# A change to a kernel

A Trainium2 kernel in raw Bass. Each change is traced through the code before it is run; then its result is given, and at the end why.

## The inputs

From the reference program:

~~~python
D_MODEL = 1024
BATCH = 1
SEQ = 256
DEPTH = 2
HEAD_DIM = 64
HGRN_WIDTH = D_MODEL // 4
HGRN_HEADS = HGRN_WIDTH // HEAD_DIM
HGRN_KEY_DIM = HEAD_DIM
HGRN_VAL_DIM = HEAD_DIM
HGRN_KEY_WIDTH = HGRN_HEADS * HGRN_KEY_DIM
HGRN_CHUNK = 64
ATTN_WIDTH = 3 * D_MODEL // 8
ATTN_HEADS = ATTN_WIDTH // HEAD_DIM
DILATED_PAIRS = ((128, 1), (512, 4), (2048, 16))
ATTN_BLOCK = 128
NUM_BUCKETS = 32
MAX_DISTANCE = 2048
SSM_WIDTH = D_MODEL - HGRN_WIDTH - ATTN_WIDTH
SSM_HEADS = SSM_WIDTH // HEAD_DIM
SSM_GROUPS = 2
SSM_STATE = 128
SSM_CONV = 4
SSM_CHUNK = 64
SSM_CONV_CH = SSM_WIDTH + 2 * SSM_GROUPS * SSM_STATE
MIX_WIDTH = HGRN_WIDTH + ATTN_WIDTH + SSM_WIDTH
IN_SIZES = (HGRN_KEY_WIDTH, HGRN_KEY_WIDTH, HGRN_WIDTH, HGRN_WIDTH, ATTN_WIDTH, ATTN_WIDTH, ATTN_WIDTH, SSM_WIDTH, SSM_CONV_CH, SSM_HEADS)
IN_COLS = 2 * HGRN_KEY_WIDTH + 2 * HGRN_WIDTH + 3 * ATTN_WIDTH + SSM_WIDTH + SSM_CONV_CH + SSM_HEADS
PEER_HEADS = 8
PEER_NKEYS = 128
PEER_DKEY = 128
def setup_inputs(seed=0):
    out = dict(first_inputs(seed))
    for name, value in second_inputs(seed + 1).items():
        if name != "x":
            out[name + "_2"] = value
    return out
def setup_inputs(seed=0):
    import zlib
    import numpy as np
    out = dict(_drawn_inputs(seed))
    spreads = {}
    factors = {'hgrn_norm_w': 5.056,
     'q_norm_w': 8.0,
     'k_norm_w': 8.0,
     'rel_bias': 2.783,
     'ssm_d': 4.402,
     'ffn_norm_w': 8.0,
     'ret_gn_2': 8.0,
     'sg_ln_2': 8.0,
     'norm_xa_2': 8.0,
     'norm_mem_2': 8.0,
     'norm_ffn_2': 3.745,
     'final_norm_2': 2.852}
    for name, (base, spread) in spreads.items():
        noise = np.random.default_rng([zlib.crc32(name.encode()), seed]).standard_normal(out[name].shape)
        drawn = base * np.exp(spread * noise) if base else spread * noise
        out[name] = jnp.asarray(drawn.astype(out[name].dtype))
    for name, factor in factors.items():
        out[name] = (out[name] * factor).astype(out[name].dtype)
    return out
~~~

## The kernel

This version passes the check below. Parts that the changes do not touch are left out, as marked.

~~~python
from collections import defaultdict
from contextlib import ExitStack, contextmanager
import numpy as np
import concourse.bass as bass
from concourse import mybir
ALU = mybir.AluOpType
ACT = mybir.ActivationFunctionType
AX = mybir.AxisListType
F32 = mybir.dt.float32
F32R = mybir.dt.float32r
U32 = mybir.dt.uint32
P = 128
# ... lines 13 to 21 left out
HG_HEADS, AT_HEADS, SS_HEADS = 4, 6, 6
HG_W, AT_W, SS_W = HG_HEADS * HEAD, AT_HEADS * HEAD, SS_HEADS * HEAD
# ... lines 24 to 28 left out
REL = T + P - 1
# ... lines 30 to 130 left out
N_COMMON = 3 * P + 16
N_HYBRID_CONST = 2 * (T + P) + REL + len(MASKED) * P
# ... lines 133 to 135 left out
    def __init__(self, before=None):
# ... lines 137 to 142 left out
    def count(self, name=None, stream=None):
        counted = stream or self.own_name
        self.counts[counted] += 1
        if name:
            name = self.named(name)
            assert name not in self.steps.marks, name
            self.steps.marks[name] = (counted, [(loop, base[counted]) for loop, _, base in self.path],
                                      self.counts[counted])
        return self.steps.semaphores[counted], 16 if stream else 1
# ... lines 152 to 180 left out
        mine = {name: i for name, i, _ in self.path}
# ... lines 182 to 198 left out
    def at(self, name, back=0):
        if self.steps.known is None:
            return self.steps.semaphores["dma_start"], 1
        marks = self.steps.known.marks
        if self.named(name) in marks:
            return self.value(*marks[self.named(name)], back)
        last = [f"{name}@hybrid{DEPTH - 1}"]
        return self.value(*marks[next(k for k in (name, *last) if k in marks)], back)
    def mine(self, lag=0):
        loops = [(loop, base[self.own_name]) for loop, _, base in self.path]
        return self.value(self.own_name, loops, self.counts[self.own_name] - lag)
def constants():
# ... lines 211 to 226 left out
    dist = np.maximum(T - 1 - np.arange(REL), 0)
# ... lines 228 to 231 left out
    hybrid[0:BUCKETS, 2 * (T + P):2 * (T + P) + REL] = np.arange(BUCKETS)[:, None] == bucket[None]
    t = np.arange(P)[None]
    for n, span in enumerate(MASKED):
        at = 2 * (T + P) + REL + n * P
# ... lines 236 to 239 left out
        at = h * (T + P)
# ... lines 241 to 243 left out
    at = 4 * (T + P)
# ... lines 245 to 250 left out
def build(nc, dram, out, steps):
    ctx = ExitStack()
    with ctx:
# ... lines 254 to 259 left out
        with nc.sbuf_tensor("h_t", [P, KD, T], F32) as HT:
            pass
        HT_LO = sb("h_t_lo", [P, KD, T], F32R)
        with nc.sbuf_tensor("ring_lo", [P, RAW_SLOTS, CHUNK_SIZE], F32R) as RAW_LO:
# ... lines 264 to 266 left out
        COMMON = sb("common_sb", [P, N_COMMON])
        with nc.sbuf_tensor("hot_second0", [P, GROUP, 2, P], F32R) as HOT2_EVEN:
            pass
        with nc.sbuf_tensor("h_t_expert", [P, KD, T], F32R) as HT_EXPERT:
            pass
        PHASE = sb("phase_sb", [P, max(N_PHASE_CONST, KD * T)])
        HPAR = sb("hybrid_params", [P, N_HYBRID])
        LB = sb("lower", [P, 16])
        STAT = sb("stat", [P, 128])
        with nc.sbuf_tensor("one_hot", [P, 3072], F32) as ONE:
            pass
        with nc.sbuf_tensor("hot_first", [P, 2, GROUP, P], F32R) as HOT1, \
                nc.sbuf_tensor("hot_mask", [P, GROUP, P], F32) as MASK:
            pass
        with nc.sbuf_tensor("out_hi", [P, OUT_SLOTS, D], F32R) as OUT_HI:
# ... lines 282 to 288 left out
        with nc.sbuf_tensor("out_lo", [P, OUT_SLOTS, D], F32R) as OUT_LO:
# ... lines 290 to 292 left out
        with nc.sbuf_tensor("arena", [P, 32768], F32) as ARENA:
# ... lines 294 to 306 left out
        with nc.sbuf_tensor("held_lo", [P, HELD, 512], F32R) as HELD_LO:
# ... lines 308 to 310 left out
        with nc.sbuf_tensor("hk_t", [P, 2, T], F32) as HK, nc.sbuf_tensor("gate_parts", [P, T, 2], F32R) as PARTS, \
                nc.sbuf_tensor("late_b", [P, 2, GROUP * 64], F32) as LATE_B:
            pass
        with nc.sbuf_tensor("held_hi", [P, HELD_SLOTS, 512], F32R) as HELD_HI:
            pass
        HT_HI = sb("h_t_hi", [P, KD, T], F32R)
        PS = ctx.enter_context(nc.psum_tensor("ps", [P, 8, 512], F32))
        IDENT, FLIP = COMMON[:, 0:P], COMMON[:, P:2 * P]
        IOTA, IOTA16 = COMMON[:, 2 * P:3 * P], COMMON[:, 3 * P:3 * P + 16]
        bias_rows = nc.dram_tensor("bias_rows", [AT_HEADS, REL], F32, kind="Internal").ap()
# ... lines 321 to 332 left out
        SCR = split(SCR_, "p (t d) -> p t d", t=TT)
# ... lines 334 to 338 left out
        (SCORE, PT, XDT, XSK, SZ), mix_at = carve(score_at, AT_HEADS * (T + P), AT_HEADS * 3 * P, *[TT * SS_W] * 3)
        PT = split(PT, "p (h k t) -> p h k t", h=AT_HEADS, k=3)
        XDT, XSK, SZ = (split(a, "p (t n) -> p t n", t=TT) for a in (XDT, XSK, SZ))
        decayed, end = carve(score_at + AT_HEADS * (T + P), *[2 * T] * 8)
# ... lines 343 to 346 left out
        (MIX, BIAS, DT, DC, CD, HANK, QKT, SUM, RISE, GRAM, CROSS, RESET), _ = carve(
            mix_at, TT * D, AT_HEADS * (T + P), 6 * T, T, TT * 64, AT_HEADS * T, 6 * T, 2 * T, 2 * T, 4 * T, 2 * T, 2 * T)
# ... lines 349 to 351 left out
        HANK = split(HANK, "p (h i) -> p h i", h=AT_HEADS)
        QKT = split(QKT, "p (c t) -> p c t", c=6)
        SCORE1, BIAS1 = (split(a[:, 0:AT_HEADS * T], "p (h s) -> p h s", h=AT_HEADS) for a in (SCORE, BIAS))
        SCORE0, BIAS0 = (split(a[:, AT_HEADS * T:], "p (h s) -> p h s", h=AT_HEADS) for a in (SCORE, BIAS))
# ... lines 356 to 370 left out
        HKR = ONE[:, 0:TT * 3 * P].rearrange("p (t c n) -> p t c n", t=TT, c=3)
# ... lines 372 to 376 left out
        WSM, VN, YC = (ONE[:, n * 512:(n + 1) * 512] for n in range(3))
# ... lines 378 to 421 left out
        def front_high(a, j, *ns):
            for n in ns:
# ... lines 424 to 427 left out
                a.e.activation(front_hi(j, n), RAW[:, 4 * (j % 2) + n, :], ACT.Copy).then_inc(*a.count(f"h{j}c{n}_hi"))
# ... lines 429 to 457 left out
                                            start=n == 0 and c % 2 == 0 and kc == 0 and i == 0,
                                            stop=n == 3 and kc == 1 and i == 2, skip_group_check=True)
                m.then_inc(*pe.count(f"h{j}c{n}_mm"))
            pe.mark(f"h{j}_mm")
        def peer_block(sp, which, b, slot, l, name=None):
            n = 2 * D
            if which == "down":
                ap = bass.AP(tensor=dram["peer_down"].tensor, offset=l * (NKEYS * NKEYS * D) + b * (2 * P * D),
                             ap=[[D, P], [P * D, 2], [1, D]])
                view = RING[:, slot, 0:n].rearrange("p (j n) -> p j n", j=2)
            else:
                ap = bass.AP(tensor=dram["peer_up"].tensor, offset=l * (NKEYS * NKEYS * D) + b * (2 * D),
                             ap=[[NKEYS * D, P], [1, n]])
                view = RING[:, slot, n:2 * n]
            sp.e.dma_start(view, ap).then_inc(*sp.count(name, f"dma_{which}{slot}"))
        def early_gates(s):
            return ARENA[:, s * FEW * 64:(s + 1) * FEW * 64].rearrange("p (j n) -> p j n", j=FEW)
        def late_stage(n):
            return (LATE_A, LATE_B)[n // 2 % 2][:, n % 2, :]
        def late_of(s):
            return late_stage(s // 2)[:, s % 2 * FEW * 64:(s % 2 + 1) * FEW * 64].rearrange("p (j n) -> p j n", j=FEW)
        def gate_sums(s, part, late):
            bank = GATE_BANKS[s % 3]
            sums = PS[:, bank:bank + 2, :].rearrange("p b (j i n) -> p (b j) i n", i=2, n=P)
            return sums[:, :, part, late * 64:(late + 1) * 64]
        def raw(which, slot):
            return RING[:, slot, 0:2 * D] if which == "down" else RING[:, slot, 2 * D:4 * D]
        def act_bank(b):
            return b if b < 2 else 4 + b % 2
        def act_of(b):
            return ARENA[:, GATES + 512 * b:GATES + 512 * (b + 1)]
        def out_slot(b, j):
            return (2 * SPLIT.index(b) + j) % OUT_SLOTS
        def out_slot_free(b, j):
            n = 2 * SPLIT.index(b) + j - OUT_SLOTS
            return f"out_mm{SPLIT[n // 2]}{n % 2}"
        def held_slot(b):
# ... lines 495 to 501 stand in the diff
                a.e.activation(SCR[:, t, :], src[:, t, :], ACT.Square, accum_out=STAT[:, 48 + t:49 + t]) \
                    .then_inc(*a.count(f"{tag}_sq{t}"))
            a.e.wait_ge(*a.at(f"{tag}_ms"))
            a.e.activation(STAT[:, 52:54], STAT[:, 50:52], ACT.Sqrt).then_inc(*a.count(f"{tag}_sd"))
        def norm_vector(v, tag, src):
            v.e.wait_ge(*v.at(f"{tag}_sq1"))
            v.e.tensor_scalar(STAT[:, 50:52], STAT[:, 48:50], 1.0 / D, EPS, ALU.mult, ALU.add) \
                .then_inc(*v.count(f"{tag}_ms"))
            v.e.wait_ge(*v.at(f"{tag}_sd"))
            v.e.reciprocal(STAT[:, 54:56], STAT[:, 52:54]).then_inc(*v.count())
            v.e.wait_ge(*v.mine())
            for t in range(TT):
                v.e.tensor_scalar(SCR[:, t, :], src[:, t, :], STAT[:, 54 + t:55 + t], None, ALU.mult) \
                    .then_inc(*v.count(f"{tag}_xn{t}"))
        def spin(pe, n, bank):
            for _ in range(n):
                pe.e.matmul(PS[:, bank, 0:T], IDENT, COMMON[:, 0:T], start=True, stop=True)
        def turn_tensor(pe, tag, src, nk, ready, free=(), turns=0):
            for name in free:
                pe.e.wait_ge(*pe.at(name))
            spin(pe, turns, 7)
            for t in range(TT):
                pe.e.wait_ge(*pe.at(ready[t]))
                for k0 in range(0, nk, 4):
                    kn = min(4, nk - k0)
                    for k in range(k0, k0 + kn):
                        m = pe.e.transpose(PS[:, 4 + 2 * t + k0 // 4, (k - k0) * P:(k - k0 + 1) * P],
                                           src[:, t, k * P:(k + 1) * P], IDENT)
                    m.then_inc(*pe.count(f"{tag}_t{t}{k0 // 4}"))
        def turn_vector(v, tag, dst, nk, weight):
            for t in range(TT):
                for k0 in range(0, nk, 4):
                    kn = min(4, nk - k0)
                    v.e.wait_ge(*v.at(f"{tag}_t{t}{k0 // 4}"))
                    src = PS[:, 4 + 2 * t + k0 // 4, 0:kn * P].rearrange("p (k n) -> p k n", k=kn)
                    to = dst[:, k0:k0 + kn, t * P:(t + 1) * P]
                    name = f"{tag}_done" if t == TT - 1 and k0 + 4 >= nk else None
# ... lines 539 to 581 left out
        def hybrid_pool(p):
            for l in p.layers("hybrid", DEPTH):
                p.e.wait_ge(*p.at("hybrid_start"))
                p.e.wait_ge(*p.mine())
                p.e.tensor_tensor(LB[:, 15:16], COMMON[:, 0:1], COMMON[:, 0:1], ALU.add).then_inc(*p.count())
# ... lines 587 to 591 left out
                p.e.wait_ge(*p.at("bias_out"))
                p.e.dma_start(HANK, bass.AP(tensor=bias_rows.tensor, offset=0,
                                            ap=[[1, P], [REL, AT_HEADS], [1, T]])) \
# ... lines 595 to 600 left out
        def hybrid_scalar(a, l):
            norm_scalar(a, "n1", X, ["hybrid_start"])
            a.e.wait_ge(*a.at("h0_mm"))
            a.e.activation(HQ.rearrange("p c t -> p (c t)"), PS[:, 0, :], ACT.Copy, scale=HEAD ** -0.5) \
# ... lines 605 to 609 left out
            for t in range(TT):
                a.e.activation(HV[:, t, :], PS[:, 2 + t, 0:HG_W], ACT.Copy).then_inc(*a.count("h1_ev" if t else None))
# ... lines 612 to 621 left out
            def tokens_out(j):
                _, _, _, c0, w = HYBRID_BLOCKS[j]
                a.e.wait_ge(*a.at(f"h{j}_mm"))
                for t in range(TT):
                    a.e.activation(U[:, t, c0 - 768:c0 - 768 + w], PS[:, 2 * (j % 2) + t, 0:w], ACT.Copy) \
                        .then_inc(*a.count(f"h{j}_ev" if t else None))
            def channels_out(j):
                a.e.wait_ge(*a.at(f"h{j}_mm"))
                for b in range(2):
                    c = 4 * (j - 4) + 2 * b
                    n = min(2, CONV_TILES - c)
                    a.e.activation(XB[:, c:c + n, 3:T + 3],
                                   PS[:, 2 * (j % 2) + b, 0:n * T].rearrange("p (c t) -> p c t", c=n), ACT.Copy) \
                        .then_inc(*a.count("h4_ev" if j == 4 and b else None))
            a.e.wait_ge(*a.at("gram128"))
            a.e.activation(CROSS.rearrange("p (i n) -> p i n", i=2), PS[:, 6:8, 0:2 * P], ACT.Copy) \
# ... lines 638 to 641 left out
            a.e.activation(grams[0:CHUNK, :, :, CHUNK:P],
                           PS[0:CHUNK, 4:6, 0:T].rearrange("p i (n t) -> p i n t", t=CHUNK), ACT.Copy) \
# ... lines 644 to 646 left out
            for s in (0, 64):
                a.e.activation(grams[s:s + 32, :, :, s + 32:s + 64],
                               PS[s:s + 32, 6:8, :].rearrange("p i (n t) -> p i n t", t=P)[:, :, :, s + 32:s + 64],
                               ACT.Copy).then_inc(*a.count("merge32" if s else None))
            tokens_out(3)
            a.e.wait_ge(*a.at("w1"))
            a.e.wait_ge(*a.mine())
            a.e.activation(FS.rearrange("p c t -> p (c t)").rearrange("p (t n) -> p t n", t=TT),
                           U[:, :, 0:HG_W], ACT.Silu).then_inc(*a.count("g_silu"))
            a.e.wait_ge(*a.at("qk_ms"))
            a.e.activation(STAT[:, 88:112], STAT[:, 64:88], ACT.Sqrt).then_inc(*a.count("qk_sd"))
            a.e.wait_ge(*a.at("hg_ms"))
            a.e.activation(STAT[:, 120:128], STAT[:, 112:120], ACT.Sqrt).then_inc(*a.count("hg_sd"))
            channels_out(4)
            channels_out(5)
            a.e.wait_ge(*a.at("dt_clear"))
            a.e.activation(DT[0:SS_HEADS, 0, :], PS[0:SS_HEADS, 3, T:2 * T], ACT.Copy).then_inc(*a.count("h5_ev"))
            a.e.wait_ge(*a.at("dt_neg"))
            a.e.activation(DT[0:SS_HEADS, 3, :], DT[0:SS_HEADS, 2, :], ACT.Exp).then_inc(*a.count())
            a.e.wait_ge(*a.mine())
            a.e.activation(DT[0:SS_HEADS, 3, :], DT[0:SS_HEADS, 3, :], ACT.Ln, bias=1.0).then_inc(*a.count())
            a.e.activation(STAT[0:SS_HEADS, 56:57], hpar("a_log")[0:SS_HEADS], ACT.Exp).then_inc(*a.count("dt_log"))
            a.e.wait_ge(*a.at("at_max"))
            for h in range(AT_HEADS):
                for t, s in ((0, SCORE0), (1, SCORE1)):
                    c = t * AT_HEADS + h
                    a.e.activation(s[:, h, :], s[:, h, :], ACT.Exp, bias=STAT[:, c:c + 1],
                                   accum_out=STAT[:, 12 + c:13 + c]) \
                        .then_inc(*a.count("at_exp" if h == 5 and t == 1 else None))
            for n in range(5):
                a.e.wait_ge(*a.at(f"pt{n}"))
                w = min(4, 18 - 4 * n) * P
                a.e.activation(PT.rearrange("p h k t -> p (h k t)")[:, n * 512:n * 512 + w], PS[:, 4 + n % 4, 0:w],
                               ACT.Copy).then_inc(*a.count(f"pt{n}_ev"))
            tokens_out(6)
            a.e.wait_ge(*a.at("conv"))
            for c in range(CONV_TILES):
                a.e.activation(XC[:, c, :], XC[:, c, :], ACT.Silu, bias=hpar("conv_b", c, c + 1)) \
                    .then_inc(*a.count(f"xc{c}"))
            tokens_out(7)
            a.e.wait_ge(*a.mine())
# ... lines 688 to 693 stand in the diff
            a.e.activation(STAT[:, 24:28], STAT[:, 16:20], ACT.Sqrt).then_inc(*a.count("ss_sd"))
            norm_high(a, "mx")
            front_high(a, 9, 2, 3)
            front_high(a, 10, 0, 1)
            norm_squares(a, "n2", ["h8_x0", "h8_x1", "h9_x0", "h9_x1"], 0)
            front_high(a, 10, 2, 3)
            norm_squares(a, "n2", ["h8_x0", "h8_x1", "h9_x0", "h9_x1"], 1)
            norm_root(a, "n2")
            norm_high(a, "n2")
            front_high(a, 11, 0, 1, 2, 3)
            for j in (10, 11):
                a.e.wait_ge(*a.at(f"h{j}_mm"))
                for b in range(2):
                    h = 4 * (j - 10) + 2 * b
                    a.e.activation(PQ[:, h:h + 2, :].rearrange("p h t -> p (h t)"), PS[:, 2 * (j % 2) + b, :],
                                   ACT.Copy).then_inc(*a.count(f"h{j}_ev" if b else None))
            for t in range(TT):
                a.e.wait_ge(*a.at(f"key_mm{t}"))
                for b in range(4):
                    to = SC[:, t, :, :].rearrange("p (h c) n -> p h c n", c=2)[:, 4 * (b % 2):4 * (b % 2) + 4, b // 2, :]
                    a.e.activation(to, PS[:, 4 * t + b, :].rearrange("p (h n) -> p h n", h=4), ACT.Copy) \
                        .then_inc(*a.count(f"key_ev{t}" if b == 3 else None))
            def act_out(b):
                a.e.wait_ge(*a.at(f"act_mm{b}"))
                a.e.activation(act_of(b), PS[:, act_bank(b), :], ACT.Gelu_apprx_tanh).then_inc(*a.count(f"act_ev{b}"))
            for b in range(LEAD):
                act_out(b)
                if b == LEAD - 2:
                    a.e.wait_ge(*a.at("best_off"))
                    a.e.activation(BESTV, OFF, ACT.Exp).then_inc(*a.count("best_exp"))
            def hot_high(n):
                a.e.wait_ge(*a.at(f"mask{n}"))
                if n >= 2:
                    a.e.wait_ge(*a.at(f"sum{2 * n - 3}"))
                for j in range(GROUP):
                    at = n * GROUP + j
                    a.e.activation(HOT2[n % 2][:, j, 0, :], MASK[:, j, :], ACT.Copy,
                                   scale=PARTS[:, at, 0:1].bitcast(F32)) \
                        .then_inc(*a.count(f"hot_high{n}" if j == GROUP - 1 else None))
            def gates_high(s):
# ... lines 734 to 736 left out
                a.e.activation(early_gates(s), gate_sums(s, 0, 0), ACT.Copy).then_inc(*a.count())
                a.e.activation(late_of(s), gate_sums(s, 0, 1), ACT.Copy).then_inc(*a.count(f"high{s}"))
# ... lines 739 to 755 left out
            def high(which, slot, name):
                to = DOWN_HI if which == "down" else UP_HI
                a.e.activation(to[:, slot, :], raw(which, slot), ACT.Copy).then_inc(*a.count(name))
            def up_high(b, j):
# ... lines 760 to 764 left out
                a.e.activation(OUT_HI[:, out_slot(b, j), :], up_raw(b, j), ACT.Copy).then_inc(*a.count(f"up_hi{b}{j}"))
            for b in range(HELD):
# ... lines 767 to 769 left out
                if b + 1 in SPLIT:
# ... lines 771 to 774 left out
                    a.e.activation(held_slot(b + 1), act_of(b + 1), ACT.Copy).then_inc(*a.count(f"held_hi{b + 1}"))
                    up_high(b + 1, 1)
                if b == HELD - 10:
                    a.e.activation(HT_EXPERT[:, :, :], HT[:, :, :], ACT.Copy).then_inc(*a.count("ht_hi"))
# ... lines 779 to 788 left out
            def coef_high(b, name):
                a.e.activation(COEF_HI[:, b, :], GELU[:, b, :], ACT.Copy).then_inc(*a.count(name))
# ... lines 791 to 828 left out
        def hybrid_tensor(pe, l):
            turn_tensor(pe, "n1", SCR, KD, ["n1_xn0", "n1_xn1"], ["hybrid_start"], 16)
# ... lines 831 to 834 left out
            for h in range(AT_HEADS):
# ... lines 836 to 910 left out
            def heads():
                return [(h, QKT[64 * (h % 2):64 * (h % 2) + 64, h // 2, :],
                         QKT[64 * (h % 2):64 * (h % 2) + 64, 3 + h // 2, :]) for h in range(AT_HEADS)]
# ... lines 914 to 960 left out
            for h in range(AT_HEADS):
# ... lines 962 to 1101 left out
            pe.e.wait_ge(*pe.at("up_lo_last"))
            pe.e.wait_ge(*pe.at("coef_lo_last1"))
            out_of_parts(1, last=True).then_inc(*pe.count("out_last1"))
        def hybrid_vector(v, l):
# ... lines 1106 to 1115 left out
            v.e.memset(XB[:, :, 0:3], 0.0).then_inc(*v.count("hybrid_start"))
# ... lines 1117 to 1186 left out
            for n, span in enumerate(MASKED + [0]):
                at = 2 * (T + P) + REL + n * P
# ... lines 1189 to 1192 left out
                v.e.tensor_copy(LB[:, 14:15], COMMON[:, 0:1]).then_inc(*v.count())
# ... lines 1194 to 1430 left out
            for b in range(2):
# ... lines 1432 to 1435 left out
                if b == 0:
                    v.e.wait_ge(*v.at("up_hi_last"))
                    low("up", 1, "up_lo_last")
# ... lines 1439 to 1452 left out
        def top_keys(v, t):
            S = SC[:, t, :, :]
            v.e.wait_ge(*v.at(f"key_ev{t}"))
            def best(scores, spare, values, index, n):
                v.e.wait_ge(*v.mine())
                v.e.tensor_copy(LB[:, 14:15], COMMON[:, 0:1]).then_inc(*v.count())
# ... lines 1459 to 1461 left out
                v.e.tensor_copy(LB[:, 14:15], COMMON[:, 0:1]).then_inc(*v.count())
# ... lines 1463 to 1467 left out
                v.e.tensor_copy(LB[:, 14:15], COMMON[:, 0:1]).then_inc(*v.count())
# ... lines 1469 to 1471 left out
                v.e.tensor_copy(LB[:, 14:15], COMMON[:, 0:1]).then_inc(*v.count())
# ... lines 1473 to 1532 left out
            v.e.wait_ge(*v.mine())
            for t in range(TT):
                v.e.tensor_tensor(HKR[:, t, 2, :].rearrange("p (h k) -> p h k", h=PEER_HEADS),
                                  BESTV[:, t, :].rearrange("p (h k) -> p h k", h=PEER_HEADS),
                                  STAT[:, 16 + 8 * t:24 + 8 * t].unsqueeze(2).broadcast_to([P, PEER_HEADS, TOPK]),
                                  ALU.mult).then_inc(*v.count("hkr" if t else None))
            for t in range(TT):
                v.e.wait_ge(*v.at(f"hk_t{t}"))
                o = slice(t * P, (t + 1) * P)
                v.e.tensor_copy(PARTS[:, o, 0], PS[:, t, 2 * P:3 * P]).then_inc(*v.count())
                v.e.tensor_copy(HK[:, :, o], PS[:, t, 0:2 * P].rearrange("p (c n) -> p c n", c=2)).then_inc(*v.count())
                v.e.wait_ge(*v.mine(1))
                v.e.tensor_tensor(PARTS[:, o, 1], PS[:, t, 2 * P:3 * P], PARTS[:, o, 0].bitcast(F32), ALU.subtract) \
                    .then_inc(*v.count("hk_read" if t else None))
        def bc16(ap):
            return ap.unsqueeze(2).broadcast_to([P, ap.shape[1], TOPK])
        def chunk_view(g, w, which):
            return which.rearrange("p (k w) -> p k w", w=w)
        def done(*key):
            return f"c{AT[key]}_mm"
        def load_chunk(sp, g):
            _, src, l, k0, k, c0, w = CHUNKS[g]
            if g >= RAW_SLOTS:
                sp.e.wait_ge(*sp.at(f"c{g - RAW_SLOTS}_mm"))
            cols = COLUMNS[src]
            ap = bass.AP(tensor=dram[src].tensor, offset=l * (ROWS.get(src, D) * cols) + k0 * P * cols + c0,
                         ap=[[cols, P], [P * cols, k], [1, w]])
            sp.e.dma_start(RAW[:, g % RAW_SLOTS, :].rearrange("p (k w) -> p k w", w=w), ap) \
                .then_inc(*sp.count(f"c{g}_in", f"dma_w{g % RAW_SLOTS}"))
        def split_scalar(a, g):
            a.e.wait_ge(*a.at(f"c{g}_in"))
            if g >= HI_SLOTS:
                a.e.wait_ge(*a.at(f"c{g - HI_SLOTS}_mm"))
            a.e.activation(W_HI[:, g % HI_SLOTS, :], RAW[:, g % RAW_SLOTS, :], ACT.Copy).then_inc(*a.count(f"c{g}_hi"))
        def split_vector(v, g):
            v.e.wait_ge(*v.at(f"c{g}_hi"))
            v.e.tensor_tensor(RAW_LO[:, g % RAW_SLOTS, :], RAW[:, g % RAW_SLOTS, :],
                              W_HI[:, g % HI_SLOTS, :].bitcast(F32), ALU.subtract).then_inc(*v.count(f"c{g}_lo"))
# ... lines 1571 to 1576 stand in the diff
                a.e.wait_ge(*a.at(ready[2 * half + t]))
                o = slice(half * 512, (half + 1) * 512)
                a.e.activation(SCR[:, t, o], X[:, t, o], ACT.Square, accum_out=STAT[:, 44 + 2 * half + t:45 + 2 * half + t]) \
                    .then_inc(*a.count(f"{tag}_sq{t}{half}"))
        def norm_root(a, tag):
            a.e.wait_ge(*a.at(f"{tag}_ms"))
            a.e.activation(STAT[:, 52:54], STAT[:, 50:52], ACT.Sqrt).then_inc(*a.count(f"{tag}_sd"))
        def norm_high(a, tag):
            for t, half in PIECES:
                a.e.wait_ge(*a.at(f"{tag}_m{t}{half}"))
                a.e.activation(HT_HI[:, 4 * half:4 * half + 4, t * P:(t + 1) * P],
                               HT[:, 4 * half:4 * half + 4, t * P:(t + 1) * P], ACT.Copy) \
                    .then_inc(*a.count(f"{tag}_h{t}{half}"))
        def norm_scale(v, tag):
            v.e.wait_ge(*v.at(f"{tag}_sq11"))
            v.e.tensor_tensor(STAT[:, 50:52], STAT[:, 44:46], STAT[:, 46:48], ALU.add).then_inc(*v.count())
            v.e.wait_ge(*v.mine())
            v.e.tensor_scalar(STAT[:, 50:52], STAT[:, 50:52], 1.0 / D, EPS, ALU.mult, ALU.add) \
                .then_inc(*v.count(f"{tag}_ms"))
            v.e.wait_ge(*v.at(f"{tag}_sd"))
            v.e.reciprocal(STAT[:, 54:56], STAT[:, 52:54]).then_inc(*v.count())
            v.e.wait_ge(*v.mine())
            for t, half in PIECES:
                o = slice(half * 512, (half + 1) * 512)
                v.e.tensor_scalar(SCR[:, t, o], X[:, t, o], STAT[:, 54 + t:55 + t], None, ALU.mult) \
                    .then_inc(*v.count(f"{tag}_xn{t}{half}"))
        def norm_turn(pe, tag, banks, free=()):
            for name in free:
                pe.e.wait_ge(*pe.at(name))
            for t, half in PIECES:
                pe.e.wait_ge(*pe.at(f"{tag}_xn{t}{half}"))
                for k in range(4):
                    m = pe.e.transpose(PS[:, banks[t] + half, k * P:(k + 1) * P],
                                       SCR[:, t, half * 512 + k * P:half * 512 + (k + 1) * P], IDENT)
                m.then_inc(*pe.count(f"{tag}_t{t}{half}"))
        def norm_low(v, tag, banks, weight, to=HT_LO):
            def scaled(t, half):
                v.e.wait_ge(*v.at(f"{tag}_t{t}{half}"))
                w = weight[:, 4 * half:4 * half + 4].unsqueeze(2).broadcast_to([P, 4, P])
                v.e.tensor_tensor(HT[:, 4 * half:4 * half + 4, t * P:(t + 1) * P],
                                  PS[:, banks[t] + half, :].rearrange("p (k n) -> p k n", k=4), w, ALU.mult) \
                    .then_inc(*v.count(f"{tag}_m{t}{half}"))
            def low(t, half):
                o = (slice(None), slice(4 * half, 4 * half + 4), slice(t * P, (t + 1) * P))
                v.e.wait_ge(*v.at(f"{tag}_h{t}{half}"))
                v.e.tensor_tensor(to[o], HT[o], HT_HI[o].bitcast(F32), ALU.subtract) \
                    .then_inc(*v.count(f"{tag}_l{t}{half}"))
            scaled(*PIECES[0])
            scaled(*PIECES[1])
            low(*PIECES[0])
            scaled(*PIECES[2])
            low(*PIECES[1])
            scaled(*PIECES[3])
            low(*PIECES[2])
            low(*PIECES[3])
        def add_half(v, name, bank, half, last):
            v.e.wait_ge(*v.at(last))
            for t in range(TT):
                x = X[:, t, half * 512:(half + 1) * 512]
                v.e.tensor_tensor(x, PS[:, bank + t, :], x, ALU.add).then_inc(*v.count(f"{name}{t}{half}"))
        def added(name):
# ... lines 1638 to 1645 stand in the diff
                .then_inc(*sp.count("second_const_in", "dma_const"))
            sp.e.dma_start(MEMX, dram["mem_2"].rearrange("b (t p) d -> p (b t) d", p=P)) \
                .then_inc(*sp.count("mem_in", "dma_start"))
            for g in range(RAW_SLOTS, len(CHUNKS)):
                load_chunk(sp, g)
        def second_pool(p):
            def params(l, name):
                p.e.dma_start(SPAR[:, 0:N_SECOND],
                              bass.AP(tensor=dram["second_par"].tensor, offset=l * (P * N_SECOND),
                                      ap=[[N_SECOND, P], [1, N_SECOND]])).then_inc(*p.count(name, "dma_params"))
            def after(name):
                p.e.wait_ge(*p.at(name))
                p.e.wait_ge(*p.mine())
                p.e.tensor_tensor(LB[:, 15:16], COMMON[:, 0:1], COMMON[:, 0:1], ALU.add).then_inc(*p.count())
            after("hybrid_end")
            params(0, None)
            o, n = SECOND_PARAMS["norm_mem"]
            for l in range(DEPTH):
                p.e.dma_start(MEMW[:, l * n:(l + 1) * n],
                              bass.AP(tensor=dram["second_par"].tensor, offset=l * (P * N_SECOND) + o,
                                      ap=[[N_SECOND, P], [1, n]])) \
                    .then_inc(*p.count("mem_params_in" if l else None, "dma_params"))
            after("mem_next11")
            p.e.dma_start(mem_next, wide(MEM_NEXT)).then_inc(*p.count("mem_next_out", "dma_spill"))
            after("mem_next_out")
            after(done(0, "v", 1, 3))
            p.e.dma_start(wide(MT), mem_next).then_inc(*p.count("mem_next_in", "dma_spill"))
            after("nf0_m11")
            params(1, "second_params_in1")
            after(done(1, "v", 1, 3))
            p.e.dma_start(FINAL, bass.AP(tensor=dram["final_norm_2"].tensor, offset=0, ap=[[0, P], [1, D]])) \
                .then_inc(*p.count("final_in", "dma_params"))
        def second_scalar(a):
            state = {"g": 0}
            def upto(*key):
                end = min(AT[key] + 3, len(CHUNKS) - 1)
                while state["g"] <= end:
                    split_scalar(a, state["g"])
                    state["g"] += 1
            def out_of_bank(to, bank, name, func=ACT.Copy):
# ... lines 1686 to 1696 left out
            def mem_high(l, ready):
                for t, half in PIECES:
                    o = (slice(None), slice(4 * half, 4 * half + 4), slice(t * P, (t + 1) * P))
                    a.e.wait_ge(*a.at(ready(t, half)))
                    a.e.activation(MT_HI[o], MT[o], ACT.Copy).then_inc(*a.count(f"mt{l}_h{t}{half}"))
            for l in range(DEPTH):
# ... lines 1703 to 1727 left out
                if l == 0:
                    a.e.wait_ge(*a.at("mem_ms"))
                    a.e.activation(STAT[:, 36:38], STAT[:, 34:36], ACT.Sqrt).then_inc(*a.count("mem_sd"))
                for j in MIXED:
                    if l == 0 and j == 7:
                        mem_high(0, lambda t, half: f"mem_m{t}{half}")
                    if j == 10:
                        upto(l, "s", 9, 3)
                        a.e.wait_ge(*a.at(f"ln{l}_var"))
                        a.e.activation(STAT[:, 100:102], STAT[:, 98:100], ACT.Sqrt).then_inc(*a.count(f"ln{l}_sd"))
                        if l == 0:
                            a.e.wait_ge(*a.at("mem_next_out"))
                    if j == 11:
                        upto(l, "s", 10, 3)
                        a.e.wait_ge(*a.at(f"gn{l}_var"))
                        a.e.activation(STAT[:, 80:88], STAT[:, 72:80], ACT.Sqrt).then_inc(*a.count(f"gn{l}_sd"))
                    if j == 13:
                        a.e.wait_ge(*a.at(f"conv{l}"))
                        a.e.activation(YA_HI[:, :, :], YA, ACT.Copy).then_inc(*a.count(f"ya{l}_hi"))
                    if j == 14:
                        upto(l, "s", 13, 3)
                        for t in range(TT):
                            o = (slice(None), slice(0, 4), slice(t * P, (t + 1) * P))
                            a.e.wait_ge(*a.at(f"rr{l}_m{t}"))
                            a.e.activation(BRANCH_HI[o], RT[o], ACT.Copy).then_inc(*a.count(f"rr{l}_h{t}"))
                        for t in range(TT):
                            a.e.wait_ge(*a.at(f"yc{l}_t{t}"))
                            a.e.activation(BRANCH_HI[:, 4:6, t * P:(t + 1) * P],
                                           PS[:, 6 + t, 0:2 * P].rearrange("p (k n) -> p k n", k=2), ACT.Copy) \
                                .then_inc(*a.count(f"yc{l}_h{t}"))
                    to, c0, func = ((QKVG, 0, ACT.Copy) if j == 6 else (QKVG, 512, ACT.Copy) if j == 7 else
# ... lines 1759 to 1764 left out
                for half in range(2):
                    upto(l, *(("b", 1, 1), ("o", 1, 0))[half])
                    for t in range(TT):
                        a.e.wait_ge(*a.at(f"mg{l}_t{t}{half}"))
                        a.e.activation(HT_HI[:, 4 * half:4 * half + 4, t * P:(t + 1) * P],
                                       PS[:, MERGE_BANKS[half] + t, :].rearrange("p (k n) -> p k n", k=4), ACT.Copy) \
# ... lines 1771 to 1835 left out
                for n in range(D_FF // 256):
# ... lines 1837 to 1843 left out
                    a.e.activation(wide(FF_HI[:, 2 * n:2 * n + 2, :]), FF[:, n % 2, :], ACT.Copy) \
                        .then_inc(*a.count(f"ff_hi{l}{n}"))
                upto(l, "w", 1, KF // 2 - 1)
        def second_tensor(pe):
# ... lines 1848 to 1894 left out
            for l in range(DEPTH):
# ... lines 1896 to 1910 left out
                for j in MIXED:
# ... lines 1912 to 1915 left out
                    if l == 0 and j == 6:
                        for t in range(TT):
                            wait(f"mem_xn{t}")
                            for half in range(2):
                                for k in range(4):
                                    m = pe.e.transpose(PS[:, 4 + 2 * t + half, k * P:(k + 1) * P],
                                                       SCR[:, t, half * 512 + k * P:half * 512 + (k + 1) * P], IDENT)
# ... lines 1923 to 2098 left out
        def second_vector(v):
# ... lines 2100 to 2108 left out
            def center(tag, src, dst, n, at):
# ... lines 2110 to 2112 left out
                v.e.tensor_copy(LB[:, 14:15], COMMON[:, 0:1]).then_inc(*v.count())
# ... lines 2114 to 2128 left out
            def mem_norm():
# ... lines 2130 to 2136 left out
                for t in range(TT):
                    v.e.tensor_scalar(SCR[:, t, :], MEMX[:, t, :], STAT[:, 38 + t:39 + t], None, ALU.mult) \
# ... lines 2139 to 2323 left out
                heads_low(2, "x", 0, 0)
                heads_low(3, "x", 0, 1)
                if l == 0:
                    upto(0, "x", 0, 3)
                    mem_low(1)
                for half in range(2):
                    upto(l, "x", half, 3)
                    add_half(v, f"x{l}", 4 * half, half, done(l, "x", half, 3))
                v.e.wait_ge(*v.mine())
                norm_scale(v, f"nf{l}")
                if l == 0:
                    upto(1, "k", 1, 0)
                norm_low(v, f"nf{l}", NF_BANKS, spar("norm_ffn"))
                for n in range(D_FF // 256):
                    upto(l, "f", n, 1, 1)
                    v.e.wait_ge(*v.at(done(l, "f", n, 1, 1)))
                    v.e.wait_ge(*v.at(f"silu{l}{n}"))
                    if n >= 2:
                        v.e.wait_ge(*v.at(f"ff_lo{l}{n - 2}"))
                    v.e.tensor_tensor(FF[:, n % 2, :], PS[:, 2 * (n % 2) + 1, :], SILU[:, n % 2, :], ALU.mult) \
                        .then_inc(*v.count(f"ff{l}{n}"))
                    v.e.wait_ge(*v.at(f"ff_hi{l}{n}"))
                    v.e.tensor_tensor(wide(FF_LO[:, 2 * n:2 * n + 2, :]), FF[:, n % 2, :],
                                      wide(FF_HI[:, 2 * n:2 * n + 2, :]).bitcast(F32), ALU.subtract) \
                        .then_inc(*v.count(f"ff_lo{l}{n}"))
                for half in range(2):
                    upto(l, "w", half, KF // 2 - 1)
                    add_half(v, f"w{l}", 4 + 2 * half, half, done(l, "w", half, KF // 2 - 1))
                v.e.wait_ge(*v.mine())
        @block.sync
        def _(eng):
            sp = Program(eng, "sync", steps)
            eng.dma_start(X[:, :, :], dram["x"].rearrange("b (t p) d -> p (b t) d", p=P)) \
                .then_inc(*sp.count(None, "dma_start"))
            eng.dma_start(COMMON[:, :], dram["common"]).then_inc(*sp.count(None, "dma_start"))
            eng.dma_start(PHASE[0:BUCKETS, 0:REL], dram["hybrid_const"][0:BUCKETS, 2 * (T + P):2 * (T + P) + REL]) \
                .then_inc(*sp.count(None, "dma_start"))
# ... lines 2361 to 2367 stand in the diff
                    if j == 0:
                        sp.e.wait_ge(*sp.at("bias_mm"))
                        sp.e.dma_start(PHASE[:, 0:N_HYBRID_CONST], dram["hybrid_const"]) \
                            .then_inc(*sp.count("phase_in", "dma_const"))
                    if j < FIRST_SPLIT:
                        continue
                    for n in range(4):
                        if j < FIRST_SPLIT + 2:
                            sp.e.wait_ge(*sp.at(f"h{j - 2}_mm"))
                        else:
                            sp.e.wait_ge(*sp.at(f"h{j - 2}c{n}_mm"))
                        split_block(sp, l, j, n)
                n = len(HYBRID_BLOCKS)
                for b in range(2):
                    sp.e.wait_ge(*sp.at(f"h{n - 2 + b}_mm"))
                    peer_block(sp, "down", b, b, l, f"down_in{b}")
                    peer_block(sp, "up", b, b, l, f"up_in{b}")
                for b in range(2, HELD + 2):
                    sp.e.wait_ge(*sp.at(f"act_mm{b - 2}"))
                    peer_block(sp, "down", b, b % 2, l, f"down_in{b}")
                    i = b - 2 - LEAD
                    for n in range(LATE_BY[i - 1] if i > 0 else 0, LATE_BY[i] if i >= 0 else 0):
                        sp.e.wait_ge(*sp.at(f"low{2 * n + 1}"))
                        sp.e.dma_start(late_gates[:, n * GROUP * 64:(n + 1) * GROUP * 64], late_stage(n)) \
                            .then_inc(*sp.count(f"late_out{n}", f"dma_late{n % STAGES}"))
                for b in range(2, HELD):
                    for j in range(2):
                        sp.e.wait_ge(*sp.at(f"up_lo{b - 2}{j}" if b - 2 in SPLIT else f"out_mm{b - 2}{j}"))
                        ap = bass.AP(tensor=dram["peer_up"].tensor, offset=l * (NKEYS * NKEYS * D) + b * (2 * D) + j * D,
                                     ap=[[NKEYS * D, P], [1, D]])
                        sp.e.dma_start(up_raw(b, j), ap).then_inc(*sp.count(f"up_in{b}{j}", f"dma_w{2 + 2 * (b % 2) + j}"))
                    if b - 2 in BACK:
                        k, n = BACK[b - 2], GATES // len(BACK)
                        if k == 0:
                            sp.e.wait_ge(*sp.at(f"fold{HELD - 1}"))
                            for late in range(GROUPS_OF_TOKENS - STAGES, GROUPS_OF_TOKENS):
                                sp.e.wait_ge(*sp.at(f"late_out{late}"))
                        sp.e.dma_start(ARENA[:, k * n:(k + 1) * n], late_gates[:, k * n:(k + 1) * n]) \
                            .then_inc(*sp.count(f"late_in{k}", "dma_back"))
                for b in range(2):
                    sp.e.wait_ge(*sp.at(f"up_lo{HELD - 2 + b}1"))
                    peer_block(sp, "up", HELD + b, b, l, f"up_first{b}")
                sp.e.wait_ge(*sp.at("down_lo_first0"))
                with sp.loop("peer", BLOCKS // 4 - 1) as i:
                    for b in range(2):
                        sp.e.wait_ge(*sp.at(f"down_lo{b}", back=1))
                        peer_block(sp, "down", i * 2 + (BLOCKS // 2 + 2 + b), b, l, f"down{b}")
                    sp.e.wait_ge(*sp.at("up_lo0", back=1))
# ... lines 2416 to 2421 stand in the diff
                .then_inc(*sp.count("out_done", "dma_out"))
            sp.e.wait_ge(*sp.at("out_done"))
        @block.gpsimd
        def _(eng):
            p = Program(eng, "pool", steps)
# ... lines 2427 to 2433 stand in the diff
        def _(eng):
            a = Program(eng, "scalar", steps)
# ... lines 2436 to 2444 stand in the diff
            second_scalar(a)
            norm_scalar(a, "end", X, ["w111"])
        @block.tensor
        def _(eng):
            pe = Program(eng, "tensor", steps)
            pe.e.wait_ge(*pe.at("start_in"))
            eng.matmul(PS[0:AT_HEADS, 6, 0:REL], STAT[0:BUCKETS, 0:AT_HEADS],
                       PHASE[0:BUCKETS, 0:REL], start=True, stop=True) \
                .then_inc(*pe.count("bias_mm"))
            for l in pe.layers("hybrid", DEPTH):
                hybrid_tensor(pe, l)
            second_tensor(pe)
        @block.vector
        def _(eng):
            v = Program(eng, "vector", steps)
            v.e.wait_ge(*v.at("start_in"))
            raw = LB[:, 0:4].rearrange("p (l c) -> p l c", l=DEPTH)
            off = LB[:, 6:10].rearrange("p (l c) -> p l c", l=DEPTH)
            eng.tensor_tensor(LB[:, 4:6], LB[:, 0:2], LB[:, 2:4], ALU.max).then_inc(*v.count())
            v.e.wait_ge(*v.mine())
            eng.tensor_tensor(off, raw, LB[:, 4:6].unsqueeze(1).broadcast_to([P, DEPTH, 2]), ALU.subtract) \
                .then_inc(*v.count("lower_off"))
            v.e.wait_ge(*v.at("lower_exp"))
            eng.tensor_tensor(LB[:, 4:6], LB[:, 6:8], LB[:, 8:10], ALU.add).then_inc(*v.count())
            v.e.wait_ge(*v.mine())
            eng.reciprocal(LB[:, 4:6], LB[:, 4:6]).then_inc(*v.count())
            v.e.wait_ge(*v.mine())
            eng.tensor_tensor(off, off, LB[:, 4:6].unsqueeze(1).broadcast_to([P, DEPTH, 2]), ALU.mult) \
                .then_inc(*v.count())
            v.e.wait_ge(*v.mine())
            eng.tensor_tensor(LB[:, 10:12], LB[:, 6:8], LB[:, 6:8], ALU.subtract).then_inc(*v.count())
            eng.tensor_tensor(LB[:, 12:14], LB[:, 6:8], LB[:, 8:10], ALU.add).then_inc(*v.count())
            v.e.wait_ge(*v.mine())
            eng.tensor_tensor(LB[:, 12:14], LB[:, 12:14], LB[:, 6:8], ALU.subtract).then_inc(*v.count())
            v.e.wait_ge(*v.at("bias_mm"))
            for l in v.layers("hybrid", DEPTH):
                hybrid_vector(v, l)
            second_vector(v)
# ... lines 2483 to 2485 left out
            eng.tensor_tensor(SCR, SCR, FINAL.unsqueeze(1).broadcast_to([P, TT, D]), ALU.mult) \
# ... lines 2487 to 2536 left out
~~~

## The check

Each version is built for the chip and then run in the instruction-level simulator with its race detector on. The run must end, and the outputs must be finite and agree with the reference within bounds. A version can fail by a data race, a semaphore race, a deadlock, NaN or inf, wrong values, a read of memory that it has not written, or a refusal by the build. The simulator fills memory that was never written with NaN and refuses most reads of bytes that still belong to an earlier tile.

## Change 1, to the kernel above

~~~diff
--- before.py
+++ after.py
@@ -495,7 +495,11 @@
             return HELD_HI[:, SPLIT.index(b) % HELD_SLOTS, :]
         def up_raw(b, j):
             return RING[:, b % 2, (2 + j) * D:(3 + j) * D]
+        def root_table(a):
+            a.e.wait_ge(*a.mine())
+            a.e.activation(STAT[:, 63:64], COMMON[:, 0:1], ACT.Sqrt).then_inc(*a.count())
         def norm_scalar(a, tag, src, ready):
+            root_table(a)
             for name in ready:
                 a.e.wait_ge(*a.at(name))
             for t in range(TT):
@@ -688,6 +692,7 @@
             a.e.activation(SZ, U[:, :, 1408:1792], ACT.Silu).then_inc(*a.count("z_silu"))
             a.e.wait_ge(*a.at("dec"))
             a.e.activation(SCORE, SCORE, ACT.Exp).then_inc(*a.count("dec_exp"))
+            root_table(a)
             front_high(a, 8, 0, 1, 2, 3)
             front_high(a, 9, 0, 1)
             a.e.wait_ge(*a.at("ss_ms"))
@@ -1571,6 +1576,8 @@
         def wide(ap):
             return ap.rearrange("p k t -> p (k t)")
         def norm_squares(a, tag, ready, only=None):
+            if not only:
+                root_table(a)
             for t, half in PIECES:
                 if only not in (None, half):
                     continue
@@ -1638,8 +1645,6 @@
             return [f"{name}{t}{half}" for half in range(2) for t in range(TT)]
         def second_loads(sp):
             for g in range(RAW_SLOTS):
-                if g == 0:
-                    sp.e.wait_ge(*sp.at("up_lo_last"))
                 load_chunk(sp, g)
             sp.e.wait_ge(*sp.at("hybrid_end"))
             sp.e.dma_start(PHASE[:, 0:N_SECOND_CONST], dram["second_const"]) \
@@ -2361,7 +2366,6 @@
             eng.dma_start(STAT[0:BUCKETS, 0:AT_HEADS], dram["rel_bias"]).then_inc(*sp.count(None, "dma_start"))
             eng.dma_start(LB[:, 0:4], dram["lower_bounds"]).then_inc(*sp.count("start_in", "dma_start"))
             for l in sp.layers("hybrid", DEPTH):
-                sp.e.wait_ge(*sp.at("hybrid_start"))
                 for j in range(len(HYBRID_BLOCKS)):
                     if j < FIRST_SPLIT:
                         weight_block(sp, HYBRID_BLOCKS, "h", l, j)
@@ -2416,6 +2420,7 @@
                     peer_block(sp, "up", i * 2 + (BLOCKS // 2 + 2), 0, l, "up0")
                     sp.e.wait_ge(*sp.at("up_lo1"))
                     peer_block(sp, "up", i * 2 + (BLOCKS // 2 + 3), 1, l, "up1")
+                sp.e.wait_ge(*sp.at("up_lo_last"))
             second_loads(sp)
             sp.e.wait_ge(*sp.at("result"))
             eng.dma_start(out.rearrange("b (t p) d -> p (b t) d", p=P), SCR) \
@@ -2427,7 +2432,7 @@
             p.e.wait_ge(*p.at("start_in"))
             p.e.tensor_tensor(LB[:, 15:16], COMMON[:, 0:1], COMMON[:, 0:1], ALU.add).then_inc(*p.count())
             p.e.wait_ge(*p.at("bias_sb"))
-            eng.dma_start(bias_rows, SCR[0:AT_HEADS, 0, 0:REL]).then_inc(*p.count("bias_out", "dma_bias_out"))
+            eng.dma_start(bias_rows, ONE[0:AT_HEADS, 0:REL]).then_inc(*p.count("bias_out", "dma_bias_out"))
             hybrid_pool(p)
             second_pool(p)
         @block.scalar
@@ -2436,9 +2441,7 @@
             a.e.wait_ge(*a.at("lower_off"))
             eng.activation(LB[:, 6:10], LB[:, 6:10], ACT.Exp).then_inc(*a.count("lower_exp"))
             a.e.wait_ge(*a.at("bias_mm"))
-            eng.activation(SCR[0:AT_HEADS, 0, 0:REL], PS[0:AT_HEADS, 6, 0:REL], ACT.Copy) \
-                .then_inc(*a.count("bias_sb"))
-            a.e.wait_ge(*a.at("bias_out"))
+            eng.activation(ONE[0:AT_HEADS, 0:REL], PS[0:AT_HEADS, 6, 0:REL], ACT.Copy).then_inc(*a.count("bias_sb"))
             for l in a.layers("hybrid", DEPTH):
                 hybrid_scalar(a, l)
             a.e.wait_ge(*a.at("hybrid_end"))
~~~

### Trace

1. The hunks, in order.
   - A: `root_table(a)` is new. It waits for the scalar engine's own count and runs Sqrt from `COMMON[:, 0:1]` into `STAT[:, 63:64]`, with one unnamed increment. `norm_scalar` calls it first.
   - B: `root_table(a)` also runs after `dec_exp`.
   - C: `norm_squares` calls it `if not only`.
   - D: `second_loads` loses the `up_lo_last` wait at `g == 0`.
   - E: the sync layer loop loses its `hybrid_start` wait.
   - F: sync waits for `up_lo_last` after the peer loop, inside the layer loop.
   - G: `bias_out` reads `ONE[0:AT_HEADS, 0:REL]` instead of `SCR`.
   - H: the scalar engine writes the bias to `ONE` and no longer waits for `bias_out`.

2. Hunk A, operands. Source and destination are `[128, 1]` fp32 in SBUF, which is legal for ScalarE. Column 0 of `COMMON` belongs to `IDENT`, so Sqrt sees 1 and 0 and gives finite values. `COMMON` is loaded before `start_in`. The scalar engine first waits for `lower_off`, which the vector engine raises after its own `start_in` wait, so the column is written.

3. Does column 63 belong to someone? Printed `STAT` uses nearby are 44:48, 48:50, 50:52, 52:54, 54:56, 56:57, 64:88 and 88:112. The first DMA writes columns 0:6. None covers 63. Successive root tables write the same byte range, but each waits for `a.mine()`, which includes the previous one. Uses in left-out lines cannot be checked.

4. Hunks A to C, counts. `if not only` is true for `None` and for 0 and false for 1. The `n2` pair with 0 then 1 therefore adds one call. The increments are unnamed and `count` adds them to the scalar semaphore before later marks are taken, so every later named value moves with them. Can `a.mine()` block for ever? It waits only for instructions already issued on the same engine, whose own waits precede it. It closes.

5. Hunks G and H, `SCR`. The old wait stopped the `n1` squares from overwriting `SCR` under the bias DMA. Now the DMA reads `ONE`, so `SCR` has no bias reader. The DMA waits for `bias_sb`, raised by the copy that writes `ONE[0:6, 0:383]`. Since REL = 256 + 127 = 383, the slice fits in 3072 columns, and all bytes read are written.

6. Who may overwrite `ONE` while the DMA reads? `ONE` is released at its `pass`, so `HOT1`, `MASK` and `OUT_HI` can lie on it. Of the printed users, `HKR`, the masks and the output parts come late in a layer, and `WSM`, `VN` and `YC` belong to the second block. Pool waits `p.at("bias_out")` before loading `HANK`; the attention score path takes its bias from that load, and the keys depend on the later mix. `bias_out` therefore comes long before those writes. Layer 1 never repeats the copy.

7. PSUM bank 6. The bias copy reads bank 6, and the `n1` transposes with t=1 write banks 6 and 7. Those wait for `n1_xn1`, which follows `n1_sd`, issued by scalar after the bias copy; `spin` uses bank 7. The removed wait did not carry this order. It closes.

8. Hunk E, layer 0. Sync starts its first weight blocks before `hybrid_start`. The ring has no earlier contents. The `PHASE` rewrite still has `wait_ge(*sp.at("bias_mm"))`, the reader of the bucket table. It closes.

9. Hunks D to F, ring. At the end of layer 0 sync now waits for `up_lo_last`, then starts layer 1. Raw blocks sit at `RAW[:, 4 * (j % 2) + n, :]`, filling both ring slots. `low("up", 1, "up_lo_last")` is the last vector reading of raw up slot 1. It waits for `up_hi_last`, so the scalar reading is also over. Earlier lows precede it on VectorE, whose queue the Trainium skill (PSUM page) calls strict FIFO, and the counted semaphore covers them. In layer 1 the same wait precedes `second_loads`, as the removed line did. The ring closes on the printed readers.

10. Semaphores. `up_lo_last` is signalled once per layer by the vector engine, and sync has no duty between its last `up1` load and this wait that the vector still needs. No cycle. Layer 1's ring DMAs raise streams whose layer 0 waits are behind `up_lo_last` through the data they released. `phase_in` of layer 0 was met long before.

11. `PHASE` in layer 1. `HOT2_EVEN` and `HT_EXPERT` are released just before `PHASE = sb(...)`, whose size is `max(N_PHASE_CONST, KD * T)`; `HT_EXPERT` is KD * T = 2048 columns. So `HT_EXPERT` lies under `PHASE`. The layer 1 DMA writes at least 2 * 384 + 383 = 1151 columns there. Its printed waits are now `up_lo_last` of layer 0 and `bias_mm`, already met. Can the tensor engine still read `HT_EXPERT`?

12. Following the skew of the peer loop: `up_first0/1` are loaded before the loop, the last down blocks are loaded in the last loop trip, and `up0` waits `up_lo0` with back=1 while `up1` waits `up_lo1` of the same trip. The printed tail names `coef_lo_last1`, `up_lo_last` and `out_last1`: coefficients and outputs. That fits the last pair's activations being made inside the loop, with the outputs left for the tail. `up_hi_last` on the scalar engine would then follow the Gelu of those activations, and `up_lo_last` follows it. The matmul lines themselves are left out, so this rests on the shape of the loop.

13. The remaining tail reads are coefficients and `UP_HI`, `UP_LO` parts. Sync reloads raw up slots on `up_lo` alone inside the loop, so the up parts are not ring bytes. `X` and `STAT` are not touched by the early loads.

14. The riskiest new access is the layer 1 `PHASE` DMA over `HT_EXPERT`. The line that orders it is the moved `sp.e.wait_ge(*sp.at("up_lo_last"))`, through `up_hi_last`. No printed line gives a certain fault; the remaining possibility is a race there. The forecast is a pass.

Verdict before the run: it passes the check (chance of passing: 66 in 100).

### Result

The version failed with a data race.

~~~text
RaceCondition: Single-core race (core 0)
WRITE(phase_sb) without proper synchronization with prior op READ(h_t_expert) which is PE instruction #4577, but this WRITE is only synchronized with PE instructions through #4550. The current op is SDMA packets on HWDGE queue of SP (qSPDynamicHW) engines 0,1,2,3,4,5,6,7,8,9,10,11,12,13,14,15 (#238 on engine 0).
Prior Instruction I-8284 :  PE Matmult out=[dt.float32@ps_set+2816:[[4096, 128], [1, 256]]] in=[dt.float32r@h_t_expert_set:[[2048, 128], [1, 256]], dt.float32r@down_lo_set+3072:[[4096, 128], [1, 128]]] start_tensor_calc=False stop_tensor_calc=False tile_size=(128, 128) tile_position=(0, 0) 
Current Instruction I-436 :  SP DMACopy wait:S[tensor]>=1 out=[dt.float32@phase_sb_set:[[2048, 128], [1, 1791]]] in=[dt.float32@in_hybrid_const_set:[[1791, 128], [1, 1791]]] queue=qSPDynamicHW mode=Copy oob_is_err=True cce_op=AluOpType.bypass single_packet=False ant_dge_precooked=True  update:S[dma_const]+=16
~~~

## Trying a fix

Step 11 asks the right question; step 12 answers it wrongly. The WRITE is the layer 1 load of `PHASE[:, 0:N_HYBRID_CONST]`, 1791 columns over `HT_EXPERT`. Its own wait, `S[tensor]>=1`, is `bias_mm`, met long before. PE #4577 reads `h_t_expert` with `down_lo_set+3072` and accumulates at PSUM column 2816, bank 5, where `act_bank` puts an odd block from block 3 on. The moved `up_lo_last` wait orders PE only through #4550, so the last activation matmuls are not covered. Deleting sync's `hybrid_start` wait in the layer loop set this off. The `PHASE` load needs an order after those readers, which that mark supplied before; its own wait list is likely in the left-out lines. Restoring it at the `PHASE` load, after block 0 is issued, leaves that ring load early, since the ring needs only `up_lo_last`. The later `second_const` load over `PHASE` already waits for `hybrid_end`.

~~~diff
--- before.py
+++ after.py
@@ -2372,4 +2372,5 @@
                     if j == 0:
                         sp.e.wait_ge(*sp.at("bias_mm"))
+                        sp.e.wait_ge(*sp.at("hybrid_start"))
                         sp.e.dma_start(PHASE[:, 0:N_HYBRID_CONST], dram["hybrid_const"]) \
                             .then_inc(*sp.count("phase_in", "dma_const"))
~~~

The `PHASE` load again follows the mark that ordered it in the passing version, so PE #4577 should be covered. The wait adds no increment and shifts no count. Blocks from 1 on also queue behind it, as before; only block 0 stays early. A deadlock would need `hybrid_start` to depend on block 0's successors, which the passing version excludes. A hidden race remains possible at block 0's ring bytes, at `STAT[:, 63:64]` or in `ONE`. Chance of passing: 83 in 100.

The patched version passed the check.

The run confirms that the `hybrid_start` wait closes the race on `PHASE`; the patched version was not run on a chip. It cures the fault. It gives up the early start of any weight block after block 0 that the other waits left free to start; the waits inside `weight_block` are left out, so which blocks those are cannot be told. The account of what `hybrid_start` waits for was a guess at left-out lines. No other printed place needs mending, and no other hunk was tested alone.

## Why change 1 failed

The rule is that a write into bytes shared by two tensors needs an order after every earlier access of those bytes through either; the Trainium skill's architecture page says that engines run in parallel and that unsynchronised access to the same memory is a real hazard. Before the change, the wait at the top of each sync layer protected this load. A chip could lose expert activations to constants; not run.

The trace in hindsight. Step 11 found the overlap and the pair of accesses, and asked the right question. Step 12 then answered it with "That fits the last pair's activations being made inside the loop", an assumed schedule, and step 14 passed the version on it. Nothing printed makes `up_hi_last`, a scalar copy of raw up weights, wait for the last activation matmuls; the inference that it "would then follow the Gelu" had no printed line behind it.

With `bias_mm` raised once before the loop, the DMA had no printed order after the last activation matmuls; the `act_mm` waits in sync's loads reach only the first `HELD` blocks. Step 13's list of the remaining tail reads, coefficients and up parts, is false too: PE #4577, which the moved wait does not cover, reads `h_t_expert` and `down_lo`. So is step 14's sentence that the moved `up_lo_last` wait orders the load.

Step 8 holds, but it speaks of layer 0 only: `bias_mm` covers the earlier reader of `PHASE` in that layer alone. Step 9's ring argument is not touched by this result, and the patched version still relies on it for block 0 in layer 1.

To carry over. When a wait at the top of a layer loop is replaced by a narrower one, list every DMA behind it, with every tensor sharing its destination's bytes, and require an order after each earlier reader and writer of those bytes; a mark for one buffer's readers need not cover another's.
